# A change to a kernel

A Trainium2 kernel in raw Bass. Each change is traced through the code before it is run; then its result is given, and at the end why.

## The inputs

From the reference program:

~~~python
D_MODEL = 1024
BATCH = 1
SEQ = 1024
DEPTH = 1
N_MIXERS = 2
POOL_EXPAND = 2
D_POOL = POOL_EXPAND * D_MODEL
POOL_WINDOWS = (2, 4, 8, 16)
N_POOL_GROUPS = len(POOL_WINDOWS)
POOL_GROUP = D_POOL // N_POOL_GROUPS
HEAD_DIM = 64
N_HEADS = D_MODEL // HEAD_DIM
N_KV = 4
HPG = N_HEADS // N_KV
D_ATT = N_HEADS * HEAD_DIM
D_KV = N_KV * HEAD_DIM
N_BRANCH = 3
CMP_BLOCK = 32
CMP_STRIDE = 16
CMP_HIDDEN = 4 * HEAD_DIM
SEL_BLOCK = 64
SEL_TOPN = 8
WINDOW = 256
Q_BLOCK = 64
NSA_SPLITS = (D_ATT, D_KV, D_KV, D_KV, D_KV, D_KV, D_KV, D_ATT, N_BRANCH * N_HEADS)
NSA_VALUE_SLOTS = (2, 4, 6)
D_NSA_IN = sum(NSA_SPLITS)
N_POOL_LAYERS = (DEPTH + N_MIXERS - 1) // N_MIXERS
N_NSA_LAYERS = DEPTH // N_MIXERS
DN_ALPHA = (2.0 * DEPTH) ** 0.25
DN_BETA = (8.0 * DEPTH) ** -0.25
LN_EPS = 1e-5
NEG_INF = -1e30
FORCE_SCORE = 1e9
DEPTH_2 = 2
GRID_W = 64
CTX_LEN = 256
N_HEADS_2 = D_MODEL // HEAD_DIM
A_KV_HEADS = 4
A_GROUPS = N_HEADS_2 // A_KV_HEADS
A_WINDOW = 128
A_BLOCK = 128
def setup_inputs(seed=0):
    out = dict(first_inputs(seed))
    for name, value in second_inputs(seed + 1).items():
        if name != "x":
            out[name + "_2"] = value
    return out
def setup_inputs(seed=0):
    import zlib
    import numpy as np
    out = dict(_drawn_inputs(seed))
    spreads = {}
    factors = {'ln_b': 2.734,
     'pool_scale': 79.561,
     'b_ada_2': 8.0,
     'a_sink_2': 44.691,
     'b_rel_bias_2': 4.474,
     'ctx_2': 2.864}
    for name, (base, spread) in spreads.items():
        noise = np.random.default_rng([zlib.crc32(name.encode()), seed]).standard_normal(out[name].shape)
        drawn = base * np.exp(spread * noise) if base else spread * noise
        out[name] = __import__('jax').numpy.asarray(drawn.astype(out[name].dtype))
    for name, factor in factors.items():
        out[name] = (out[name] * factor).astype(out[name].dtype)
    return out
~~~

## The kernel

This version passes the check below. Parts that the changes do not touch are left out, as marked.

~~~python
from collections import namedtuple
from contextlib import ExitStack
import numpy as np
import concourse.bass as bass
from concourse import mybir
F32 = mybir.dt.float32
F32R = mybir.dt.float32r
ALU = mybir.AluOpType
ACT = mybir.ActivationFunctionType
P = 128
D = 1024
S = 1024
C = 256
TC = S + C
KT = D // P
HALF = 512
UNIT = KT * P
HD = 64
HEADS = 16
PAIRS = HEADS // 2
# ... lines 21 to 25 left out
NO_MAX = 3e38
SLOTS = 4
GROUPS = 4
WINDOWS = (2, 4, 8, 16)
PAD = 16
W_SLOTS = 3
L1_UNITS = 14
L1_CHUNKS = 8 * 2 + 2 * 4 + 4 * 4
ADA_UNITS = 48
# ... lines 35 to 37 left out
A_UNIT = GROUPS * L1_UNITS + 4
AO_UNIT = A_UNIT + 20
B_UNIT = AO_UNIT + OUT_UNITS[0]
BO_UNIT = B_UNIT + 4 * PAIRS
# ... lines 42 to 48 left out
LAT_CHUNKS = [(0, HALF), (HALF, HALF)]
ALL_CHUNKS = LAT_CHUNKS + [(S, C)]
MOD_ORDER = ((2, 0, 1), (0, 2, 1))
# ... lines 52 to 57 left out
GRID = 64
ROWS = S // GRID
KEY_COL = (0, 8, 24, 32)
COL_TYPE = (0, 1, 1, 2)
KEY_ROWS, KEY_COLS = 12, 32
LAT_KEYS = KEY_ROWS * KEY_COLS
KEYS = LAT_KEYS + C
KEY_TILES = KEYS // P
TAB_R, TAB_C = 23, 63
# ... lines 67 to 70 left out
TILES = (S // P + C // P, S // P)
TILE0 = (0, PAIRS * TILES[0])
# ... lines 73 to 75 left out
STAGED = PAIRS - 2
# ... lines 77 to 86 left out
def lay_out(layer, unit, index):
    turns = ([(0, 4), (4, 4), (8, 2)], [(0, 4), (4, 4), (8, 4), (12, 4), (16, 2)])[layer]
    stages = []
    for stage in PLANS[layer]:
        row = []
        for kind, pair in stage:
            if kind == "t":
                row += [Chunk(0, kind, pair, n, None, t0, tn, 0, tn) for n, (t0, tn) in enumerate(turns)]
            else:
                spans = LAT_CHUNKS if layer == 1 and kind in "qg" else ALL_CHUNKS
                row += [Chunk(0, kind, pair, n, unit, t0, tn, 0, KT) for n, (t0, tn) in enumerate(spans)]
# ... lines 98 to 113 stand in the diff
B_CHUNK = AO_CHUNK + len(AO_CHUNKS)
B_STAGES, BO_CHUNK = lay_out(1, B_UNIT, B_CHUNK)
# ... lines 116 to 121 stand in the diff
def residual_counts():
    place, count = {}, [0, 0]
    for groups in RES:
        for i, group in enumerate(groups):
            count[i % 2] += 16 * len(group)
            place.update((c.index, (i % 2, count[i % 2])) for c in group)
    return place
RES_PLACE = residual_counts()
CHUNKS = tuple({part: sorted((c for c in row if (c.kind, c.pair) == part), key=lambda c: c.n)
                for row, stage in zip(rows, plan) for part in stage} for rows, plan in zip(STAGES, PLANS))
# ... lines 132 to 148 left out
    for row in A_STAGES + B_STAGES + [AO_CHUNKS, BO_CHUNKS]:
# ... lines 150 to 153 left out
def in_parts(row, parts):
    cost = [(c, k, c.tn * 0.00134 if c.kind != "t" else 0.11) for c in row for k in range(c.steps)]
    total, past = sum(t for _, _, t in cost), 0.0
    cut = [[] for _ in range(parts)]
    for c, k, t in cost:
        part = cut[min(parts - 1, int((past + t / 2) / total * parts))]
        past += t
        if part and part[-1][0] is c:
            part[-1] = (c, part[-1][1], k + 1)
        else:
            part.append((c, k, k + 1))
    return cut
# ... lines 166 to 174 stand in the diff
    parts, last = PARTS[0][pair], TILES[0] - 1
    times = {}
    for n, part in enumerate(parts):
        for c in ended(part):
            if c.kind in "qk" and c.n == 1:
                times[c.kind, c.pair] = tuple(min(n + d, last) for d in (1, 3, 4))
    return times
def rope_count(n):
    return n + 1 if n < 2 else 2 * n
class Chain:
    def __init__(self, eng, sem):
        self.eng, self.sem, self.base = eng, sem, 0
    def __call__(self, ins):
        ins.then_inc(self.sem, 1)
        self.base += 1
        self.eng.wait_ge(self.sem, self.base)
def build(nc, a):
    ctx = ExitStack()
    sems = {}
    def sem(name):
        sems[name] = ctx.enter_context(nc.semaphore(name))
        return sems[name]
# ... lines 197 to 206 left out
        return nc.alloc_sbuf_tensor_at(name, shape, dt, offset=where)
    w_hi = sb("w_hi", [P, W_SLOTS, UNIT], F32R)
    w_lo_at = at[0]
    w_lo = sb("w_lo", [P, W_SLOTS, UNIT], F32R)
# ... lines 211 to 216 left out
    ada = sb("ada", [P, ADA_UNITS, 2])
# ... lines 218 to 252 left out
    u_hi = sb("u_hi", [P, KT, TC], F32R)
    u_lo_at = at[0]
    u_lo = sb("u_lo", [P, KT, TC], F32R)
# ... lines 256 to 260 left out
    g_row = sb("g_row", [P, D], offset=after_u + 40960)
    b_row = sb("b_row", [P, D], offset=after_u + 45056)
# ... lines 263 to 273 left out
    y_buf = (a_y, b_y)
    y_all = sb("y_all", [P, KT, TC], offset=u_lo_at)
# ... lines 276 to 298 left out
    early = (sb("early0", [P, 2, TC], offset=after_u), sb("early1", [P, 2, S], offset=bk0_at))
# ... lines 300 to 303 left out
    def bank(n, count=1):
        return psum[:, n * HALF:(n + count) * HALF]
# ... lines 306 to 308 left out
    ps_pt = [bank(4), bank(5)]
    ps_out = bank(3)[:, HALF - P:HALF]
    ps_rows = [bank(2 * n, 2) for n in range(ROW_SLOTS)]
    ps_back = bank(4, 2)
    c_silu = [bank(2 * who, 2) for who in range(2)]
    ada_products = bank(4, 2)
    residual = [nc.dram_tensor(f"residual{n}", [KT, P, TC if n == 0 else S], F32, kind="Internal").ap()
                for n in range(2)]
    staged = [nc.dram_tensor(f"staged{n}", [STAGED, P, TC if n == 0 else S], F32, kind="Internal").ap()
              for n in range(2)]
# ... lines 319 to 324 stand in the diff
    u_first = sem("u_first")
    x_hi_done, x_split, x_scaled, c_ready = sem("x_hi_done"), sem("x_split"), sem("x_scaled"), sem("c_ready")
    u_used, m_split, g_hi_done, g_split = sem("u_used"), sem("m_split"), sem("g_hi_done"), sem("g_split")
    ln_var, ln_rstd = sem("ln_var"), sem("ln_rstd")
    ln_turned, ln_scaled, ln_norm, ln_back, ln_stored = sem("ln_turned"), sem("ln_scaled"), sem("ln_norm"), sem("ln_back"), sem("ln_stored")
    par_ready = sem("par_ready")
    mod_done, mod_split = sem("mod_done"), sem("mod_split")
    res_ready, res_stored = sem("res_ready"), sem("res_stored")
    res_loaded = [sem("res_loaded0"), sem("res_loaded1")]
    early_loaded = sem("early_loaded")
    rope_loaded, mask_loaded, rows_loaded = sem("rope_loaded"), sem("mask_loaded"), sem("rows_loaded")
    rope_turned, rope_scaled = sem("rope_turned"), sem("rope_scaled")
    rope_added, rows_hi = sem("rope_added"), sem("rows_hi")
    q_split, k_split, b_hi_done = sem("q_split"), sem("k_split"), sem("b_hi_done")
    tab_loaded, bias_ready = sem("tab_loaded"), sem("bias_ready")
    score_done, logit_done, prob_done = sem("score_done"), sem("logit_done"), sem("prob_done")
    rec_done, prob_scaled = sem("rec_done"), sem("prob_scaled")
# ... lines 342 to 347 stand in the diff
    dve_step, pool_step = sem("dve_step"), sem("pool_step")
    block = ctx.enter_context(nc.Block())
    def start_at_one(eng, ready, value, signals):
        for s in signals:
            eng.wait_ge(ready, value).then_inc(s, 1)
    def after(eng, signal, count):
        return eng.wait_ge(signal, count + 1)
    def consumed(eng, c):
        after(eng, pj_free[c.index % 2], c.index // 2 + 1)
# ... lines 357 to 385 left out
        pair, t = divmod(g - TILE0[layer], TILES[layer])
# ... lines 387 to 392 left out
    def y_spans(layer):
        return ((ALL_CHUNKS[0], ALL_CHUNKS[2], ALL_CHUNKS[1]), LAT_CHUNKS)[layer]
    def mod_count(layer, ch):
        return len(MODS[0]) * layer + KT * (MOD_ORDER[layer].index(ch) + 1)
    def load_tab(sp, j, h):
        table = a["bias_tab"][bass.ds(2 * j + h, 1)]
        runs = bass.AP(tensor=table.tensor, offset=table.offset, ap=[[TAB_C, 8], [1, 16], [1, TAB_RUN]])
        sp.dma_start(tab[h][:, 0:TAB_RUN], runs).then_inc(tab_loaded, 16)
    @block.sync
    def _(sp):
# ... lines 403 to 408 stand in the diff
            after(sp, ada_done, n)
            sp.dma_start(w_ada[:, :], a["w_ada"][n]).then_inc(ada_loaded, 16)
        for k in range(KT):
            if k < W_SLOTS:
                load_unit(k)
            sp.dma_start(act_buf[:, k, 0:S], a["x_t"][:, k, :]).then_inc(x_loaded[k], 16)
        load_ada(0)
        for g in range(GROUPS):
            for u in range(L1_UNITS + (4 if g == GROUPS - 1 else 0)):
# ... lines 418 to 422 left out
                if g == GROUPS - 1 and u == 9:
                    sp.wait_ge(g_split, 8 * GROUPS)
                    sp.dma_start(act_buf[:, :, S:TC], a["ctx_t"]).then_inc(ctx_loaded, 16)
        for dst, src in ((rope_cos, "rope_cos"), (rope_sin, "rope_sin")):
            sp.dma_start(dst[:, :], a[src]).then_inc(rope_loaded, 16)
        load_unit(A_UNIT + 2)
        def store_residual(layer, n):
            t0, tn = ALL_CHUNKS[MOD_ORDER[layer][n]] if layer == 0 else LAT_CHUNKS[n]
            sp.wait_ge(res_ready, KT * (3 * layer + n + 1))
            sp.dma_start(residual[layer][:, :, t0:t0 + tn].rearrange("k p n -> p k n"), act_buf[:, :, t0:t0 + tn]).then_inc(res_stored, 16)
        def store_y(layer, pair):
# ... lines 434 to 444 stand in the diff
                sp.dma_start(early[layer][:, o, :], residual[layer][o]).then_inc(early_loaded, 16)
        def load_res(layer, i):
            for c in RES[layer][i]:
                sp.dma_start(res[:, i % 2, c.t0:c.t0 + c.tn], residual[layer][c.pair, :, c.t0:c.t0 + c.tn]).then_inc(
                    res_loaded[i % 2], 16)
        def store_out(i):
            sp.wait_ge(out_ready, i + 1)
            sp.dma_start(a["out"][i], out_tile[:, i % OUT_SLOTS, :]).then_inc(out_stored[i % OUT_SLOTS], 16)
        def store_last():
            i = S // P - 1
            for h in range(2):
                half = slice(h * HALF, (h + 1) * HALF)
                sp.wait_ge(last_ready, h + 1)
                sp.dma_start(a["out"][i, :, half], out_tile[:, i % OUT_SLOTS, half]).then_inc(out_stored[i % OUT_SLOTS], 16)
        def load_out(layer):
# ... lines 460 to 465 stand in the diff
                    load_unit(unit + W_SLOTS)
                if done >= 0 and done + 2 < len(RES[layer]):
                    for c in RES[layer][done]:
                        consumed(sp, c)
                    load_res(layer, done + 2)
                if layer == 1 and n >= KT + 2:
                    store_out(n - KT - 2)
        for n in range(3):
            store_residual(0, n)
        load_unit(A_UNIT + 3)
        sp.wait_ge(res_stored, 16 * 3)
        sp.dma_start(a_mask[:, :], a["a_mask"]).then_inc(mask_loaded, 16)
        for n in range(A_UNIT + 4, A_UNIT + 4 + 3):
# ... lines 479 to 490 stand in the diff
        store_residual(1, 0)
        load_unit(B_UNIT + W_SLOTS)
        store_residual(1, 1)
        for n in range(B_UNIT + 1, B_UNIT + 4):
            load_unit(n + W_SLOTS)
        for j in range(PAIRS - 1):
            n = B_UNIT + 4 * (j + 1) + W_SLOTS
            load_unit(n)
            load_unit(n + 1)
            sp.wait_ge(bias_ready, (j + 1) * (2 * B_BUILDS))
# ... lines 501 to 514 stand in the diff
        store_last()
        for s in range(OUT_SLOTS):
            sp.wait_ge(out_stored[s], 16 * (S // P // OUT_SLOTS + (s == OUT_SLOTS - 1)))
        sp.wait_ge(res_stored, 16 * 5)
        sp.wait_ge(y_stored, 16 * 2 * STAGED)
    @block.gpsimd
    def _(pool):
        step = Chain(pool, pool_step)
        def split(n):
            slot = n % W_SLOTS
            pool.wait_ge(w_loaded[slot], 16 * (n // W_SLOTS + 1))
            pool.tensor_copy(w_hi[:, slot, :], w_raw[:, slot, :]).then_inc(w_hi_done, 1)
            pool.wait_ge(w_hi_done, n + 1)
            pool.tensor_tensor(w_lo[:, slot, :], w_raw[:, slot, :], w_hi[:, slot, :].bitcast(F32),
                               ALU.subtract).then_inc(w_split, 1)
        def residuals(layer, ch):
            t0, tn = ALL_CHUNKS[ch]
            for k in range(KT):
                pool.wait_ge(mod_done, mod_count(layer, ch) - KT + k + 1)
                x = act_buf[:, k, t0:t0 + tn]
                if ch == 2:
                    ins = pool.tensor_scalar(x, x, ALPHA_2, None, ALU.mult)
                else:
                    ins = pool.tensor_scalar(x, x, par[:, 4 + 6 * layer, k:k + 1], par[:, 5 + 6 * layer, k:k + 1],
                                             ALU.mult, ALU.add)
                ins.then_inc(res_ready, 1)
# ... lines 541 to 557 left out
        split(A_UNIT + 1)
        root(0, 4)
        root(0, 5)
        split(A_UNIT + 2)
        root(0, 6)
        root(0, 7)
        def rope(kind, pair):
            n, raw = ROPES.index((kind, pair)), a_raw[kind, pair]
            pool.wait_ge(rope_turned, n + 1)
            pool.tensor_tensor(a_swap[:, :], a_swap[:, :], rope_sin[:, :], ALU.mult).then_inc(rope_scaled, 1)
# ... lines 568 to 582 stand in the diff
        pool.wait_ge(rope_loaded, 16 * 2)
        for j in range(PAIRS):
# ... lines 585 to 596 stand in the diff
        for n in range(AO_UNIT + W_SLOTS, AO_UNIT + KT + W_SLOTS):
            split(n)
        for i in range(6):
            root(1, i)
            split(AO_UNIT + KT + W_SLOTS + i)
        root(1, 6)
        root(1, 7)
        split(B_UNIT + 2)
# ... lines 605 to 607 left out
        def bias_tile(j, b):
            half, kind, slot = b // 3, b % 3, b % 2
# ... lines 610 to 612 left out
            for h in range(2):
                back, tile = LAST_BIAS_USE[b]
                pool.wait_ge(logit_done, (j - back) * B_STEPS + (STEP0[1] + 2 * tile + h + 1))
                src = tab[h][:, :].rearrange("p (r c) -> p r c", c=TAB_C)
                src = src[:, r0 - KEY_ROWS + 1:r0 + 1, c0 - KEY_COLS + 1:c0 + 1][:, ::-1, ::-1]
                dst = bias[:, h, slot, 0:LAT_KEYS].rearrange("p (r c) -> p r c", c=KEY_COLS)
# ... lines 619 to 621 left out
                pool.tensor_tensor(dst, dst, rm, ALU.add).then_inc(bias_ready, 1)
# ... lines 623 to 630 left out
        for j in range(PAIRS):
            n, more = B_UNIT + 4 * (j + 1), j + 1 < PAIRS
            bias_tile(j, 2)
            if more:
                split(n + W_SLOTS)
            if not more:
                split_y(1, 0, 1)
            bias_tile(j, 3)
            if not more:
                split_y(1, 2, 3, 4)
            bias_tile(j, 4)
            if more:
# ... lines 643 to 653 stand in the diff
            pool.tensor_tensor(out, out, b_row[:, :], ALU.add).then_inc(out_ready, 1)
        for n in range(BO_UNIT + W_SLOTS, BO_UNIT + KT + W_SLOTS):
            split(n)
        pool.wait_ge(rows_loaded, 16 * 2)
        root(2, 0)
        split(BO_UNIT + KT + W_SLOTS)
        root(2, 1)
        add_row(0)
        split(BO_UNIT + KT + W_SLOTS + 1)
# ... lines 663 to 666 left out
    def _(pe):
        def product(out, w, x, first, last):
            (wh, wl), (xh, xl) = w, x
            pe.matmul(out, wh, xh, start=first, stop=False)
            pe.matmul(out, wh, xl, start=False, stop=False)
            return pe.matmul(out, wl, xh, start=False, stop=last)
# ... lines 673 to 689 left out
        def dense(c, unit, w0, xs, kts, h, low=None):
            slot, out, t = unit % W_SLOTS, pj[c % 2], slice(h * HALF, (h + 1) * HALF)
            pe.wait_ge(w_split, unit + 1)
# ... lines 693 to 698 left out
            mm.then_inc(pj_done, 1)
        def as_loaded():
            order = [(n, k) for k0 in (0, 3) for n in range(2) for k in range(k0, k0 + 3)] + [(n, k) for k in (6, 7) for n in range(2)]
            for n, k in order:
# ... lines 703 to 705 left out
                for h in range(2):
# ... lines 707 to 709 left out
                    if k == KT - 1:
                        mm.then_inc(pj_done, 1)
        as_loaded()
        for g in range(GROUPS):
            unit = g * L1_UNITS
# ... lines 715 to 742 left out
        def work(layer, part):
            for c, lo, hi in part:
                out = pj[c.index % 2]
                if lo == 0:
                    after(pe, pj_free[c.index % 2], c.index // 2)
                    if c.unit is not None:
                        pe.wait_ge(w_split, c.unit + 1)
                if c.kind == "t":
                    rows = a_raw["v", c.pair] if layer == 0 else b_vt
                    if lo == 0:
                        for v in CHUNKS[layer]["v", c.pair]:
                            consumed(pe, v)
                    for t in range(c.t0 + lo, c.t0 + hi):
                        mm = pe.transpose(out[:, (t - c.t0) * P:(t - c.t0 + 1) * P], rows[:, t * P:(t + 1) * P], ident[:, :])
                else:
                    slot = c.unit % W_SLOTS
                    for n in range(lo, hi):
                        k = c.k0 + n
                        w = slice(k * P, (k + 1) * P)
                        mm = product(out[:, 0:c.tn], (w_hi[:, slot, w], w_lo[:, slot, w]),
                                     (u_hi[:, k, c.t0:c.t0 + c.tn], u_lo[:, k, c.t0:c.t0 + c.tn]), n == 0, n == c.steps - 1)
                if hi == c.steps:
                    mm.then_inc(pj_done, 1)
        def scores(layer, g):
# ... lines 767 to 776 left out
            if layer == 0:
                spans = [(c, n, lambda k, k0=k0, n=n: k[:, k0:k0 + n]) for c, k0, n in a_tile(t)[1]]
            else:
                spans = [(0, LAT_KEYS, lambda k: b_window(k[:, 0:S], t // 4, t % 4)), (LAT_KEYS, C, lambda k: k[:, S:TC])]
            for m, (q, k) in enumerate(((qh, kh), (qh, kl), (ql, kh))):
                for c, n, keys in spans:
                    for h in range(2):
                        r = slice(h * HD, (h + 1) * HD)
                        if m == 0 and h == 1 and c == KEYS - C and g >= 3:
                            pe.wait_ge(gated, g - 2)
# ... lines 787 to 813 left out
        def outputs(layer, g):
# ... lines 815 to 817 left out
            if g:
                pe.wait_ge(gated, g)
            pe.wait_ge(logit_done, min(s + 6, STEP0[layer] + 2 * PAIRS * TILES[layer]))
# ... lines 821 to 833 left out
        def project(layer, row, n, lo=0, hi=KT):
# ... lines 835 to 889 left out
            rest_of_start(1, 3)
        def attention(layer):
            first, end = TILE0[layer], TILE0[layer] + PAIRS * TILES[layer]
            for g in range(first, end):
                pair, t, _ = steps_of(layer, g)
                if g + 1 < end:
                    scores(layer, g + 1)
# ... lines 897 to 902 stand in the diff
                            pe.wait_ge(y_split_pool, len(below))
                        work(layer, [part])
                else:
                    work(layer, PARTS[layer][pair][t])
                if g > first:
                    outputs(layer, g - 1)
# ... lines 909 to 923 stand in the diff
            whole = [c for c in OUTS[layer] if c.kind == "o"]
            for i, c in enumerate(AGAIN[layer]):
                work(layer, [(c, 0, KT)])
                if i == 0:
                    for l in whole:
                        if l.pair == KT - 1 and l.n != 1:
                            consumed(pe, l)
# ... lines 931 to 948 left out
    def _(act):
# ... lines 950 to 953 left out
        for dst, src in loads:
            act.dma_start(dst, src).then_inc(const_loaded, 16)
        def wait_chunk(c):
            act.wait_ge(pj_done, c + 1)
# ... lines 958 to 965 left out
        for g in range(GROUPS):
            for i in range(4):
# ... lines 968 to 971 left out
                for h in range(2):
                    wait_chunk(l1_chunk(g, "u", i, h))
                    src, signal = (ps_first[h], u_first) if g == 0 and i == 1 else (pj[h], pj_free[h])
                    act.activation(u_pad[i % 2][:, PAD + h * HALF:PAD + (h + 1) * HALF], src, ACT.Copy).then_inc(signal, 1)
# ... lines 976 to 988 left out
        def modulate(layer, ch, *ks):
            t0, tn = ALL_CHUNKS[ch]
            q = 6 * layer + (2 if ch == 2 else 0)
            for k in ks:
# ... lines 993 to 998 left out
                act.activation(u_hi[:, k, t0:t0 + tn], x, ACT.Identity, scale=f, bias=o).then_inc(mod_done, 1)
# ... lines 1000 to 1013 left out
        def take(layer, c):
            span, src = slice(c.t0, c.t0 + c.tn), pj[c.index % 2][:, 0:c.tn]
            if c.kind in "tpo":
                return
            act.wait_ge(pj_done, c.index + 1)
            if c.kind == "g":
                y = y_buf[layer][c.pair % 2]
                if c.n == 0 and c.pair >= 2:
                    act.wait_ge(y_stored, 16 * (STAGED * layer + c.pair - 1))
                elif c.n == 0 and c.pair == 0:
                    act.wait_ge(res_stored, 16 * (3 + 2 * layer))
                act.activation(y[:, span], src, ACT.Tanh, scale=0.5).then_inc(gate_tanh, 1)
            elif layer == 0:
# ... lines 1027 to 1031 left out
                act.activation(raw[:, span], src, ACT.Copy, scale=Q_SCALE if c.kind == "q" else 1.0).then_inc(
                    pj_free[c.index % 2], 1)
            elif c.kind == "q":
                hi = bq[c.pair % 2][0]
                act.activation(hi[:, span].rearrange("p (b r c) -> p b r c", b=4, r=8),
                               src.rearrange("p (r b c) -> p b r c", b=4, r=8), ACT.Copy).then_inc(b_hi_done, 1)
            elif c.kind == "k":
                act.activation(bk[c.pair % 2][0][:, span], src, ACT.Copy, scale=Q_SCALE).then_inc(b_hi_done, 1)
            else:
                if c.n == 0 and c.pair == 1:
                    act.wait_ge(pj_done, CHUNKS[1]["t", 0][-1].index + 1)
                elif c.n == 0 and c.pair:
                    act.wait_ge(pt_done, STEP0[1] + 2 * ((c.pair - 2) * TILES[1] + V_TILE) + 18 // V_TURNS)
                if c.n < 2:
                    for cb in range(4):
                        dst = b_vt[:, cb * HALF + c.n * C:cb * HALF + (c.n + 1) * C].rearrange("p (r c) -> p r c", c=KEY_COLS)
                        ins = act.activation(dst, src.rearrange("p (r c) -> p r c", c=GRID)[
                            :, :, KEY_COL[cb]:KEY_COL[cb] + KEY_COLS], ACT.Copy)
                else:
                    ins = act.activation(b_vt[:, 16 * P:18 * P], src, ACT.Copy)
                ins.then_inc(pj_free[c.index % 2], 1)
# ... lines 1053 to 1125 left out
        def attention(layer):
            first, end = TILE0[layer], TILE0[layer] + PAIRS * TILES[layer]
            for g in range(first, end):
                pair, t, _ = steps_of(layer, g)
                more = g + 1 < end
# ... lines 1131 to 1179 left out
    def _(dve):
# ... lines 1181 to 1189 left out
        def window(g, i):
# ... lines 1191 to 1197 left out
            src, lo, sh = u, 0, 1
            for n in range(g + 1):
                dst = win[n % 2]
                lo += sh
                step(dve.tensor_tensor(dst[:, lo:PAD + S], src[:, lo:PAD + S], src[:, lo - sh:PAD + S - sh], ALU.add))
                src, sh = dst, 2 * sh
# ... lines 1204 to 1211 left out
        def modulation(n):
            dve.wait_ge(ada_loaded, 16 * (n + 1))
            dve.wait_ge(c_ready, 2)
            for who in range(2):
                ins = dve.tensor_tensor_reduce(ada_products, w_ada[:, :], c_silu[who], 1.0, b_ada[:, n:n + 1], ALU.mult, ALU.add,
# ... lines 1217 to 1290 left out
        def scales(n):
            s = n % ROW_SLOTS
            dve.wait_ge(ln_rstd, n + 1)
            dve.tensor_scalar(neg_mean[:, s:s + 1], mean_var[:, s, 0:1], rstd[:, s:s + 1], -1.0, ALU.mult,
                              ALU.mult).then_inc(ln_scaled, 1)
        def normalise(ln, i):
# ... lines 1297 to 1302 left out
            dve.tensor_scalar(by_halves(x_hat[:, n % 2, :]), from_halves(ps_rows[s]), mean_var[:, s, 0:1], rstd[:, s:s + 1], ALU.subtract,
                              ALU.mult).then_inc(ln_norm, 1)
        def low_part(layer, ch, *ks):
            t0, tn = ALL_CHUNKS[ch]
            for k in ks:
                n = mod_count(layer, ch) - KT + k
                dve.wait_ge(mod_done, n + 1)
                dve.tensor_tensor(u_lo[:, k, t0:t0 + tn], u_tmp[:, n % MOD_SLOTS, 0:tn], u_hi[:, k, t0:t0 + tn].bitcast(F32),
                                  ALU.subtract).then_inc(mod_split, 1)
        def normalise_last(i):
            n, place = LN0[2] + i, i % 2
            if i == 0:
                dve.wait_ge(rows_loaded, 16 * 2)
# ... lines 1316 to 1319 left out
            if i < S // P - 1:
                dve.tensor_tensor(out, x_hat[:, place, :], g_row[:, :], ALU.mult).then_inc(out_scaled, 1)
                return
            for h in range(2):
                half = slice(h * HALF, (h + 1) * HALF)
                step(dve.tensor_tensor(out[:, half], x_hat[:, place, half], g_row[:, half], ALU.mult))
                dve.tensor_tensor(out[:, half], out[:, half], b_row[:, half], ALU.add).then_inc(last_ready, 1)
# ... lines 1327 to 1336 left out
        def add_rope(kind, pair):
            raw = a_raw[kind, pair]
            dve.wait_ge(rope_scaled, rope_count(ROPES.index((kind, pair))))
            ins = dve.tensor_tensor(raw[:, 0:S], raw[:, 0:S], a_swap[:, :], ALU.add)
            if (kind, pair) in ROPES[:2]:
                ins.then_inc(rope_added, 1)
                dve.wait_ge(rope_added, ROPES.index((kind, pair)) + 1)
            else:
                step(ins)
        def low_rows(kind):
            raw, (hi, lo) = a_raw[kind, 0], (aq if kind == "q" else ak)[0]
            dve.wait_ge(rows_hi, "kq".index(kind) + 1)
            dve.tensor_tensor(lo[:, :], raw[:, :], hi[:, :].bitcast(F32), ALU.subtract).then_inc(
                q_split if kind == "q" else k_split, 1)
        def split_rows(kind, pair):
# ... lines 1352 to 1355 left out
            dve.tensor_tensor(lo[:, :], raw[:, :], hi[:, :].bitcast(F32), ALU.subtract).then_inc(
# ... lines 1357 to 1365 left out
        def take(layer, c):
            span, src, free = slice(c.t0, c.t0 + c.tn), pj[c.index % 2][:, 0:c.tn], pj_free[c.index % 2]
            if c.kind == "p":
                residual_sum(layer, c)
            elif c.kind == "t":
                dve.wait_ge(pj_done, c.index + 1)
# ... lines 1372 to 1374 left out
            elif c.kind == "g":
                dve.wait_ge(gate_tanh, GATE_COUNT[c.index])
                y = y_buf[layer][c.pair % 2][:, span]
                dve.scalar_tensor_tensor(y, y, 1.0, src, ALU.add, ALU.mult).then_inc(free, 1)
            elif layer == 1 and c.kind == "q":
                dve.wait_ge(b_hi_done, HI_COUNT[c.index])
                hi, lo = (x[:, span].rearrange("p (b r c) -> p b r c", b=4, r=8) for x in bq[c.pair % 2])
                dve.tensor_tensor(lo, src.rearrange("p (r b c) -> p b r c", b=4, r=8), hi.bitcast(F32),
                                  ALU.subtract).then_inc(free, 1)
            elif layer == 1 and c.kind == "k":
                dve.wait_ge(b_hi_done, HI_COUNT[c.index])
                hi, lo = (x[:, span] for x in bk[c.pair % 2])
                dve.scalar_tensor_tensor(lo, src, Q_SCALE, hi.bitcast(F32), ALU.mult, ALU.subtract).then_inc(free, 1)
        def logit(layer, g, h):
# ... lines 1389 to 1393 left out
            if layer == 0:
                start, m0 = sink_neg[:, 2 * pair + h:2 * pair + h + 1], a_tile(t)[3]
                add = a_mask[:, m0:m0 + KEYS - c0]
                if t < 2:
                    step(dve.tensor_copy(logits[n][:, KEYS + 1:KEYS + 2], start))
            else:
                b = 3 * (t // 4) + COL_TYPE[t % 4]
                start, add = NO_MAX, bias[:, h, b % 2, :]
                dve.wait_ge(bias_ready, pair * (2 * B_BUILDS) + (2 * b + h + 1))
            dve.wait_ge(score_done, s + 1)
            dve.tensor_tensor_reduce(logits[n][:, c0 + 1:KEYS + 1], ps_score[h][:, P + c0:P + KEYS], add, -1.0,
                                     start, ALU.add, ALU.min, neg_max[:, n:n + 1]).then_inc(logit_done, 1)
# ... lines 1406 to 1419 left out
                    "p (t d) -> p t d", d=HD))
            dve.tensor_copy(prob_t[:, g % 2, h, 0:n, HD:P], ps_pt[1][:, 0:n * HD].rearrange("p (t q) -> p t q", q=HD)).then_inc(pt_dve, 1)
        def gate_output(layer, g):
            pair, t, _ = steps_of(layer, g)
            consumed(dve, CHUNKS[layer]["g", pair][t // 4])
            dve.wait_ge(pv_done, g + 1)
            out, y = ps_out, y_tile(layer, y_buf[layer][pair % 2], t)
            if layer == 1:
# ... lines 1428 to 1437 stand in the diff
            for c in row[n:]:
                if c is last_gate:
                    dve.wait_ge(res_stored, 16 * (3 + 2 * layer))
                    if layer == 0:
                        dve.wait_ge(mask_loaded, 16)
                    for h in range(2):
                        logit(layer, TILE0[layer], h)
                    for h in range(2):
                        invert(TILE0[layer], h)
# ... lines 1447 to 1476 left out
        def attention(layer):
            first, end = TILE0[layer], TILE0[layer] + PAIRS * TILES[layer]
            for g in range(first, end):
                pair, t, _ = steps_of(layer, g)
                more = g + 1 < end
                if g > first:
                    take_probs(layer, g - 1, 1)
                if more:
                    logit(layer, g + 1, 0)
                take_probs(layer, g, 0)
                if more:
                    logit(layer, g + 1, 1)
                    invert(g + 1, 0)
                    invert(g + 1, 1)
                if pair == PAIRS - 1:
# ... lines 1492 to 1497 stand in the diff
                    take(layer, c)
                if g > first:
                    gate_output(layer, g - 1)
            take_probs(layer, end - 1, 1)
            gate_output(layer, end - 1)
            for n in range(len(y_spans(layer))):
                low_y(layer, KT - 1, n)
        def residual_sum(layer, c):
            o, span = c.pair, slice(c.t0, c.t0 + c.tn)
            add = out = early[layer][:, o % 2, span]
            if c.kind == "p":
                dve.wait_ge(early_loaded, 32 * (layer + 1))
            else:
                out = act_buf[:, o, span]
            if c.kind == "o":
# ... lines 1513 to 1524 stand in the diff
                    normalise(1, i - 1)
                if layer == 1 and i >= 2:
                    normalise_last(i - 2)
                if layer == 1 and i:
                    statistics(LN0[2] + i - 1)
                if layer == 0 and i == 5:
                    low_part(1, 0, 0, 1)
                residual_sum(layer, c)
# ... lines 1533 to 1568 left out
def weight_units(w_in, w_grp, w_out, a_in, a_out, b_in, b_out):
    units, span = [], np.arange(P)
    width = GROUPS * HALF
# ... lines 1572 to 1576 left out
    pairs = np.concatenate([pair_heads(jj) for jj in range(PAIRS)])
    for kind, n in (part for stage in A_PLAN for part in stage):
# ... lines 1579 to 1585 left out
    for kind, j in (part for stage in B_PLAN for part in stage):
# ... lines 1587 to 1598 left out
def shape_tables():
# ... lines 1600 to 1605 left out
    for half in range(2):
        first = np.clip(8 * half + rr - 4, 0, ROWS - 8)[:, None]
        key = 4 * half + np.arange(KEY_ROWS)
        row_mask[:, half] = np.where((key >= first) & (key < first + 8), 0, MASKED)
    col_mask = np.zeros((P, 3, KEY_COLS))
    for kind, cb in enumerate((0, 1, 3)):
        first = np.clip(cb * 16 + qq - 8, 0, GRID - 16)[:, None]
        key = KEY_COL[cb] + np.arange(KEY_COLS)
# ... lines 1614 to 1616 left out
    before, behind = (np.where(seen, 0, MASKED) for seen in (col[None] >= p[:, None], col[None] <= p[:, None]))
# ... lines 1618 to 1653 left out
~~~

## The check

Each version is built for the chip and then run in the instruction-level simulator with its race detector on. The run must end, and the outputs must be finite and agree with the reference within bounds. A version can fail by a data race, a semaphore race, a deadlock, NaN or inf, wrong values, a read of memory that it has not written, or a refusal by the build. The simulator fills memory that was never written with NaN and refuses most reads of bytes that still belong to an earlier tile. The race detector takes semaphore waits and drains, with what follows from them, as order. Queue order serves between TensorE's matmuls and transposes, except in the row-tile case below; on another engine it does not order a compute instruction's write after an earlier compute instruction's read, whatever the distance. It also counts as data races, when nothing orders them, two engines on one PSUM bank and 32-partition quadrant, reads included; two matmuls from different row tiles of one tiling mode into one bank and quadrant; and two Pool instructions in which different Q7 cores both read or both write the same 16 partitions, the cores being counted from each operand's start partition. A wait on an engine's compute instruction covers its earlier compute instructions. Most reads of SBUF or PSUM bytes last written under another tensor's name are refused, padding included.

## Change 1, to the kernel above

~~~diff
--- before.py
+++ after.py
@@ -98,16 +98,19 @@
                 unit += 1
         if not stages:
             row.sort(key=lambda c: STARTS[layer].index((c.kind, c.n)))
+        row.sort(key=lambda c: (c.kind, c.pair, c.n) == ("g", PAIRS - 1, 1))
         stages.append([c._replace(index=index + n) for n, c in enumerate(row)])
         index += len(row)
     return stages, index
 def out_chunks(layer, unit, index):
     early, first = ((0, 2), (0, 1))[layer], ((0, 2), (0,))[layer]
     row = [("p", o, n, o, 0, KT - 1) for o in range(2) for n in early] + [("o", 2, n, 2, 0, KT) for n in first]
-    row += [("r", o, n, o, KT - 1, 1) for o in range(2) for n in early] + [("o", 2, 1, 2, 0, KT)]
+    row += [("o", 2, 1, 2, 0, KT)]
     row += [("o", o, n, o, 0, KT) for o in range(3, KT) for n in first]
     row += [("o", o, 1, KT + i, 0, KT) for i, o in enumerate(OUT_AGAIN[layer])]
     return [Chunk(index + i, kind, o, n, unit + u, *ALL_CHUNKS[n], k0, steps) for i, (kind, o, n, u, k0, steps) in enumerate(row)]
+def last_steps(layer):
+    return [c._replace(index=4 * layer + i, kind="r", k0=KT - 1, steps=1) for i, c in enumerate(EARLY[layer])]
 A_CHUNK = GROUPS * L1_CHUNKS
 A_STAGES, AO_CHUNK = lay_out(0, A_UNIT, A_CHUNK)
 AO_CHUNKS = out_chunks(0, AO_UNIT, AO_CHUNK)
@@ -116,6 +119,8 @@
 BO_CHUNKS = out_chunks(1, BO_UNIT, BO_CHUNK)
 STAGES, OUTS = (A_STAGES, B_STAGES), (AO_CHUNKS, BO_CHUNKS)
 EARLY = tuple([c for c in row if c.kind == "p"] for row in OUTS)
+LAST = tuple(last_steps(layer) for layer in range(2))
+LAST_END = {c.unit: c.index + 1 for row in LAST for c in row}
 AGAIN = tuple(row[-len(again):] for row, again in zip(OUTS, OUT_AGAIN))
 RES = tuple([[c for c in row if c.kind == "o" and c.unit == u] for u in sorted({c.unit for c in row if c.kind == "o"})]
             for row in OUTS)
@@ -166,9 +171,15 @@
 def early_parts(layer):
     a0, a1, b0, b1 = EARLY[layer]
     third = OUTS[layer][4]
-    parts = [[], [], [], [(a0, 0, 3), (a1, 0, 3)], [(a0, 3, 5), (a1, 3, 5)], [(a0, 5, 7), (a1, 5, 7)]]
-    return parts + ([[(b0, 0, 5)], [(b0, 5, 7), (b1, 0, 7)], [(third, 0, 4)], [(third, 4, 7)]], [[(b0, 0, 7)], [(b1, 0, 7)]])[layer]
-PARTS = tuple([in_parts(row, TILES[layer]) for row in STAGES[layer][1:]] + [early_parts(layer)] for layer in range(2))
+    late = STAGES[layer][-1][-1]
+    parts = [[(late, 0, 3)], [(late, 3, 6)], [(late, 6, 8)]]
+    parts += [[(a0, 0, 3), (a1, 0, 3)], [(a0, 3, 5), (a1, 3, 5)], [(a0, 5, 7), (a1, 5, 7)]]
+    return parts + ([[(b0, 0, 5)], [(b0, 5, 7), (b1, 0, 7)], [(third, 0, 4)], [(third, 4, 7)]],
+                    [[(b0, 0, 4)], [(b0, 4, 7), (b1, 0, 7)]])[layer]
+PARTS = tuple([in_parts(row, TILES[layer]) for row in STAGES[layer][1:-1]] + [in_parts(STAGES[layer][-1][:-1], TILES[layer])]
+              + [early_parts(layer)] for layer in range(2))
+Y_FIRST = (((0, HALF), (S, C)), ((0, HALF),))
+Y_LOADS = (16 * len(Y_FIRST[0]), 16 * (len(Y_FIRST[0]) + len(Y_FIRST[1])))
 def ended(part):
     return [c for c, _, hi in part if hi == c.steps]
 def rope_times(pair):
@@ -319,6 +330,7 @@
     w_loaded = [sem(f"w_loaded{n}") for n in range(W_SLOTS)]
     w_hi_done, w_split = sem("w_hi_done"), sem("w_split")
     ada_loaded, ada_done = sem("ada_loaded"), sem("ada_done")
+    last_done = sem("last_done")
     pj_done, pj_free = sem("pj_done"), [sem("pj_free0"), sem("pj_free1")]
     const_loaded, ctx_loaded = sem("const_loaded"), sem("ctx_loaded")
     x_loaded = [sem(f"x_loaded{k}") for k in range(KT)]
@@ -342,6 +354,7 @@
     pt_done, pt_act, pt_dve = sem("pt_done"), sem("pt_act"), sem("pt_dve")
     pv_done, gate_tanh, gated = sem("pv_done"), sem("gate_tanh"), sem("gated")
     y_stored, y_loaded = sem("y_stored"), [sem(f"y_loaded{k}") for k in range(STAGED)]
+    y_more, y_late_hi, y_late = [sem(f"y_more{k}") for k in range(STAGED)], sem("y_late_hi"), sem("y_late")
     y_hi_done, y_split, y_split_pool = sem("y_hi_done"), sem("y_split"), sem("y_split_pool")
     out_scaled, out_ready, last_ready = sem("out_scaled"), sem("out_ready"), sem("last_ready")
     out_stored = [sem(f"out_stored{s}") for s in range(OUT_SLOTS)]
@@ -403,6 +416,8 @@
         def load_unit(n):
             if n >= W_SLOTS:
                 sp.wait_ge(pj_done, UNIT_END[n - W_SLOTS])
+            if n - W_SLOTS in LAST_END:
+                sp.wait_ge(last_done, LAST_END[n - W_SLOTS])
             slot = n % W_SLOTS
             sp.dma_start(w_raw[:, slot, :], a["weights"][UNIT_SRC[n]]).then_inc(w_loaded[slot], 16)
         def load_ada(n):
@@ -434,11 +449,12 @@
             sp.wait_ge(gated, TILE0[layer] + (pair + 1) * TILES[layer])
             buf = y_buf[layer][pair % 2]
             sp.dma_start(staged[layer][pair], buf[:, :]).then_inc(y_stored, 16)
-        def load_y(layer):
-            sp.wait_ge(pj_done, (AO_CHUNK, BO_CHUNK)[layer])
+        def load_y(layer, loaded, spans, chunks):
+            sp.wait_ge(pj_done, chunks)
             sp.wait_ge(y_stored, 16 * STAGED * (layer + 1))
             for k in range(STAGED):
-                sp.dma_start(y_all[:, k, 0:(TC, S)[layer]], staged[layer][k]).then_inc(y_loaded[k], 16)
+                for t0, tn in spans:
+                    sp.dma_start(y_all[:, k, t0:t0 + tn], staged[layer][k, :, t0:t0 + tn]).then_inc(loaded[k], 16)
         def load_early(layer):
             sp.wait_ge(logit_done, STEP0[layer] + 2 * (PAIRS - 1) * TILES[layer])
             for o in range(2):
@@ -460,6 +476,10 @@
             sp.wait_ge(logit_done, STEP0[layer] + 2 * PAIRS * TILES[layer])
             for n in range(2):
                 load_res(layer, n)
+            if layer == 1:
+                sp.wait_ge(gated, TILE0[1] + PAIRS * TILES[1])
+                for dst, src in ((g_row, "ln_g3"), (b_row, "ln_b3")):
+                    sp.dma_start(dst[:, :], bass.AP(tensor=a[src].tensor, offset=0, ap=[[0, P], [1, D]])).then_inc(rows_loaded, 16)
             for n in range(OUT_UNITS[layer]):
                 unit, done = (AO_UNIT, BO_UNIT)[layer] + n, n - 2
                 if unit + W_SLOTS < ALL_UNITS:
@@ -479,12 +499,14 @@
             load_unit(n)
         for j in range(PAIRS - 1):
             for kind, pair in A_PLAN[j + 1]:
-                if kind != "t":
+                if kind != "t" and (kind, pair) != ("g", PAIRS - 1):
                     load_unit(CHUNKS[0][kind, pair][0].unit + W_SLOTS)
             if j < STAGED:
                 store_y(0, j)
-        load_y(0)
+        load_y(0, y_loaded, Y_FIRST[0], AO_CHUNK - 1)
         load_early(0)
+        load_unit(AO_UNIT + 2)
+        load_y(0, y_more, LAT_CHUNKS[1:], AO_CHUNK)
         for h in range(2):
             load_tab(sp, 0, h)
         load_out(0)
@@ -501,14 +523,13 @@
             for h in range(2):
                 load_tab(sp, j + 1, h)
             load_unit(n + 2)
-            load_unit(n + 3)
             if j < STAGED:
+                load_unit(n + 3)
                 store_y(1, j)
-        load_y(1)
+        load_y(1, y_loaded, Y_FIRST[1], BO_CHUNK - 1)
         load_early(1)
-        sp.wait_ge(gated, TILE0[1] + PAIRS * TILES[1])
-        for dst, src in ((g_row, "ln_g3"), (b_row, "ln_b3")):
-            sp.dma_start(dst[:, :], bass.AP(tensor=a[src].tensor, offset=0, ap=[[0, P], [1, D]])).then_inc(rows_loaded, 16)
+        load_unit(BO_UNIT + 2)
+        load_y(1, y_more, LAT_CHUNKS[1:], BO_CHUNK)
         load_out(1)
         for i in range(3, S // P - 1):
             store_out(i)
@@ -568,15 +589,24 @@
             if pair:
                 pool.tensor_tensor(raw[:, 0:S], raw[:, 0:S], rope_cos[:, :], ALU.mult).then_inc(rope_scaled, 1)
         def split_y(layer, *pairs):
-            width = (TC, S)[layer]
             for k in pairs:
                 if k < STAGED:
-                    pool.wait_ge(y_loaded[k], 16 * (layer + 1))
-                    y = y_all[:, k, 0:width]
+                    pool.wait_ge(y_loaded[k], Y_LOADS[layer])
                 else:
                     pool.wait_ge(gated, TILE0[layer] + (k + 1) * TILES[layer])
-                    y = y_buf[layer][k % 2][:, :]
-                pool.tensor_copy(u_hi[:, k, 0:width], y).then_inc(y_hi_done, 1)
+                    pool.wait_ge(pj_done, (AO_CHUNK, BO_CHUNK)[layer] - 1)
+                src = y_all[:, k, :] if k < STAGED else y_buf[layer][k % 2]
+                for t0, tn in Y_FIRST[layer]:
+                    ins = pool.tensor_copy(u_hi[:, k, t0:t0 + tn], src[:, t0:t0 + tn])
+                ins.then_inc(y_hi_done, 1)
+        def split_late(layer, *pairs):
+            for k in pairs:
+                if k < STAGED:
+                    pool.wait_ge(y_more[k], 16 * (layer + 1))
+                else:
+                    pool.wait_ge(pj_done, (AO_CHUNK, BO_CHUNK)[layer])
+                src = y_all[:, k, HALF:S] if k < STAGED else y_buf[layer][k % 2][:, HALF:S]
+                pool.tensor_copy(u_hi[:, k, HALF:S], src).then_inc(y_late_hi, 1)
         pool.wait_ge(par_ready, 2)
         for ch in MOD_ORDER[0]:
             residuals(0, ch)
@@ -585,12 +615,17 @@
             for kind, pair in A_PLAN[j]:
                 if kind in "qk":
                     rope(kind, pair)
-                if kind != "t":
+                if kind != "t" and (kind, pair) != ("g", PAIRS - 1):
                     split(CHUNKS[0][kind, pair][0].unit + W_SLOTS)
         split_y(0, *range(PAIRS - 1))
         for k in POOL_LOW[0]:
             pool.wait_ge(y_hi_done, k + 1)
-            pool.tensor_tensor(u_lo[:, k, :], y_all[:, k, :], u_hi[:, k, :].bitcast(F32), ALU.subtract).then_inc(y_split_pool, 1)
+            for t0, tn in Y_FIRST[0]:
+                ins = pool.tensor_tensor(u_lo[:, k, t0:t0 + tn], y_all[:, k, t0:t0 + tn], u_hi[:, k, t0:t0 + tn].bitcast(F32),
+                                         ALU.subtract)
+            ins.then_inc(y_split_pool, 1)
+        split(AO_UNIT + 2)
+        split_late(0, *range(KT - 1))
         pool.wait_ge(gated, TILE0[1])
         pool.memset(bias[:, :, :, LAT_KEYS:KEYS], 0.0).then_inc(pool_step, 1)
         step.base += 1
@@ -643,11 +678,16 @@
                 split(n + 1 + W_SLOTS)
             else:
                 split_y(1, 5, 6)
+                split_late(1, 0, 1, 2, 3)
             bias_tile(j, 5)
+            if not more:
+                split_late(1, 4, 5, 6)
+                split(BO_UNIT + 2)
             if more:
                 split(n + 2 + W_SLOTS)
                 first_bias(j + 1)
-                split(n + 3 + W_SLOTS)
+                if j + 2 < PAIRS:
+                    split(n + 3 + W_SLOTS)
         def add_row(t):
             pool.wait_ge(out_scaled, t + 1)
             out = out_tile[:, t % OUT_SLOTS, :]
@@ -897,6 +937,13 @@
                 turn_probs(layer, g, 0)
                 if pair == PAIRS - 1:
                     for part in PARTS[layer][pair][t]:
+                        if part[0].kind == "g":
+                            work(layer, [part])
+                            continue
+                        if part[0].n == 1:
+                            pe.wait_ge(y_late, (KT - 1) * layer + part[2])
+                            work(layer, [part])
+                            continue
                         below = [k for k in POOL_LOW[layer] if k < part[2]]
                         pe.wait_ge(y_split, LOW_COUNT[0] * layer + part[2] - len(below))
                         if below:
@@ -909,15 +956,27 @@
                 turn_probs(layer, g, 1)
             outputs(layer, end - 1)
         def last_pair_there(layer, c):
+            if c.t0 == HALF:
+                pe.wait_ge(y_late, (KT - 1) * (layer + 1))
             pe.wait_ge(y_split, LOW_COUNT[0] * layer + KT - len(POOL_LOW[layer]) + [t0 for t0, _ in y_spans(layer)].index(c.t0))
+        def last_step(layer, c):
+            last_pair_there(layer, c)
+            consumed(pe, EARLY[layer][c.index % 4])
+            slot, w = c.unit % W_SLOTS, slice(c.k0 * P, (c.k0 + 1) * P)
+            product(bank(c.index % 4)[:, 0:c.tn], (w_hi[:, slot, w], w_lo[:, slot, w]),
+                    (u_hi[:, c.k0, c.t0:c.t0 + c.tn], u_lo[:, c.k0, c.t0:c.t0 + c.tn]), True, True).then_inc(last_done, 1)
         def output_projection(layer):
             n = len(EARLY[layer])
             third = OUTS[layer][n:n + (2, 1)[layer]]
             for c in third[1 - layer:]:
                 work(layer, [(c, 0, KT - 1)])
+            for c in LAST[layer][:2]:
+                last_step(layer, c)
             for c in third:
                 last_pair_there(layer, c)
                 work(layer, [(c, KT - 1, KT)])
+            for c in LAST[layer][2:]:
+                last_step(layer, c)
             for c in OUTS[layer][n + len(third):-len(AGAIN[layer])]:
                 last_pair_there(layer, c)
                 work(layer, [(c, 0, c.steps)])
@@ -1428,10 +1487,15 @@
                 out = out.rearrange("p (r c) -> p r c", c=16)
             dve.scalar_tensor_tensor(y, out, 0.5, y, ALU.mult, ALU.mult).then_inc(gated, 1)
         def low_y(layer, k, n=0):
-            t0, tn = y_spans(layer)[n] if k == KT - 1 else (0, (TC, S)[layer])
             dve.wait_ge(y_hi_done, (KT - 1 + len(ALL_CHUNKS)) * layer + k + n + 1)
-            src = y_all[:, k, t0:t0 + tn] if k < STAGED else y_buf[layer][k % 2][:, t0:t0 + tn]
-            dve.tensor_tensor(u_lo[:, k, t0:t0 + tn], src, u_hi[:, k, t0:t0 + tn].bitcast(F32), ALU.subtract).then_inc(y_split, 1)
+            src = y_all[:, k, :] if k < STAGED else y_buf[layer][k % 2]
+            for t0, tn in Y_FIRST[layer] if k < KT - 1 else y_spans(layer)[n:n + 1]:
+                ins = dve.tensor_tensor(u_lo[:, k, t0:t0 + tn], src[:, t0:t0 + tn], u_hi[:, k, t0:t0 + tn].bitcast(F32), ALU.subtract)
+            ins.then_inc(y_split, 1)
+        def low_late(layer, k):
+            dve.wait_ge(y_late_hi, (KT - 1) * layer + k + 1)
+            src = y_all[:, k, HALF:S] if k < STAGED else y_buf[layer][k % 2][:, HALF:S]
+            dve.tensor_tensor(u_lo[:, k, HALF:S], src, u_hi[:, k, HALF:S].bitcast(F32), ALU.subtract).then_inc(y_late, 1)
         def rest_of_start(layer, n):
             row = STAGES[layer][0]
             last_gate = [c for c in row if c.kind == "g"][-1]
@@ -1492,6 +1556,9 @@
                     lows = ({1: (0,), 2: (2,), 3: (4,), 4: (6,)}, {1: (0,), 2: (1, 2), 3: (3, 4), 4: (5, 6)})[layer]
                     for k in lows.get(t, ()):
                         low_y(layer, k)
+                    late = ({5: (0,), 6: (1, 2), 7: (3, 4), 8: (5, 6)}, {5: (0, 1, 2, 3), 6: (4, 5, 6)})[layer]
+                    for k in late.get(t, ()):
+                        low_late(layer, k)
                 if layer == 0:
                     rope_due(pair, t)
                 for c in ended(PARTS[layer][pair][t]):
@@ -1513,12 +1580,20 @@
                 place, count = RES_PLACE[c.index]
                 dve.wait_ge(res_loaded[place], count)
                 add = res[:, place, span]
+            g = ada[:, 24 * layer + 16 + o, c.n // 2:c.n // 2 + 1]
+            if c.kind == "r":
+                dve.wait_ge(last_done, c.index + 1)
+                dve.scalar_tensor_tensor(out, bank(c.index % 4)[:, 0:c.tn], g, add, ALU.mult, ALU.add)
+                return
             dve.wait_ge(pj_done, c.index + 1)
-            g = ada[:, 24 * layer + 16 + o, c.n // 2:c.n // 2 + 1]
             dve.scalar_tensor_tensor(out, pj[c.index % 2][:, 0:c.tn], g, add, ALU.mult, ALU.add).then_inc(pj_free[c.index % 2], 1)
         def output_sums(layer):
             dve.wait_ge(y_split, sum(LOW_COUNT[:layer + 1]))
-            for c in OUTS[layer][len(EARLY[layer]):-len(AGAIN[layer])]:
+            n = len(EARLY[layer])
+            third = OUTS[layer][n:n + (2, 1)[layer]]
+            for c in LAST[layer][:2] + third + LAST[layer][2:]:
+                residual_sum(layer, c)
+            for c in OUTS[layer][n + len(third):-len(AGAIN[layer])]:
                 residual_sum(layer, c)
             for i, c in enumerate(AGAIN[layer]):
                 if layer == 0 and i:
~~~

### Trace

1. The diff in order:
   - `lay_out` moves chunk ("g", 7, 1) to the end of its stage.
   - `out_chunks` drops the "r" rows. `last_steps`, `LAST` and `LAST_END` recreate them off the pj chain, in banks 0 to 3.
   - `early_parts` gives tiles 0 to 2 to `late` and reshapes layer 1's last two. `PARTS`, `Y_FIRST` and `Y_LOADS` follow.
   - New semaphores: `last_done`, `y_more[k]`, `y_late_hi`, `y_late`.
   - sync: `load_unit` gains a wait, `load_y` is split by spans, the row loads move into `load_out`, and unit loads are reordered.
   - Pool: `split_y` is narrowed, `split_late` is added, and splits are reordered.
   - PE: the attention branches on part kind and on n == 1; `last_step` is added.
   - DVE: `low_y` is narrowed, `low_late` is added with its tile table, and `residual_sum` gets an "r" path.

2. Late gate chunk. `late = STAGES[layer][-1][-1]` is ("g", 7, 1), worked as (0,3), (3,6), (6,8) at tiles 0, 1, 2. It finishes its 8 steps at t = 2. `gate_output` needs it consumed only for t // 4 == 1, so from tile 4. In DVE's loop `ended(...)` takes it at t = 2. The order closes.

3. y staging. `split_y` waits `Y_LOADS` = 32 for layer 0 (2 spans of 16), and 48 for layer 1 (one further 16). The loads on `y_loaded[k]` are 2 in layer 0 and 1 in layer 1, so the counts agree. `y_more[k]` gets 16 per layer, and `split_late` waits 16 * (layer + 1). The second half is loaded after pj_done reaches AO_CHUNK, which includes the late chunk, so u_hi columns 512 to 1023 are no longer being read by it. The first-half loads wait AO_CHUNK - 1, while the late chunk reads only columns 512 to 1023. The y_all bytes overlying u_lo are therefore disjoint too.

4. Weight slots. UNIT_END of the late unit now includes the late chunk. The load of AO_UNIT + 2 or BO_UNIT + 2 is postponed until after `load_early`, and its Pool split likewise. In B the skipped `n + 3` at j = 6 is B_UNIT + 28 + 3 + 3 = BO_UNIT + 2, which agrees. For A the position of the g unit rests on A_PLAN, which is left out.

5. PSUM of `last_step`. The banks are c.index % 4, so 0 to 3, overlapping `ps_rows`, and bank 3 holds `ps_out`. Does anything still read `ps_out`? `last_pair_there` waits for the y_split increments of pair 7, which DVE issues after `gate_output(layer, end - 1)`. That engine's earlier reads are covered. The "r" sum has no increment of its own, but DVE's next pj_free increment comes later on the same engine, and a wait on it covers the read. The later row transposes are in left-out lines.

6. Which chunks do a0, a1, b0, b1 name? The printed line is `for o in range(2) for n in early`, with o outer. For layer 0, early = (0, 2): a0 = (0,0), a1 = (0,2), b0 = (1,0), b1 = (1,2). No n equals 1, so the branch `part[0].n == 1` is never taken there. For layer 1, early = (0, 1): a0 = (o 0, n 0), a1 = (o 0, n 1), b0 = (o 1, n 0), b1 = (o 1, n 1). `EARLY` keeps that row order.

7. Layer 1's last pair, by tile. TILES[1] = 8, and the list has 3 + 3 + 2 = 8 entries.
   - t = 3: (a0, 0, 3), (a1, 0, 3)
   - t = 4: (a0, 3, 5), (a1, 3, 5)
   - t = 5: (a0, 5, 7), (a1, 5, 7)
   - t = 6: (b0, 0, 4)
   - t = 7: (b0, 4, 7), (b1, 0, 7)

   At t = 3 part a1 has n == 1, so PE executes `pe.wait_ge(y_late, (KT - 1) * layer + part[2])` = 7 + 3 = 10.

8. Who raises y_late? Only `low_late` increments it. Layer 0 runs k = 0 at t = 5, (1, 2) at 6, (3, 4) at 7 and (5, 6) at 8, seven in all. Layer 1's table is `{5: (0, 1, 2, 3), 6: (4, 5, 6)}`. Before DVE's iteration t = 5 of pair 7 in layer 1, y_late is therefore 7.

9. Can DVE reach iteration 5 while PE stands in iteration 3? PE's order in iteration 3 is `scores(g + 1)` for tile 4, `turn_probs(g, 0)`, the parts, then `outputs(g - 1)` for tile 2, then `turn_probs(g, 1)`. PE is held in the parts, so tile 2's outputs are not issued. DVE in iteration 3 can do `take_probs` for tile 2, the logits of tile 4 and `take_probs(layer, g, 0)`, then comes to `gate_output(layer, g - 1)`. That contains `dve.wait_ge(pv_done, g + 1)` for tile 2, whose attention output comes from the held `outputs` call. DVE stops in iteration 3, two iterations before the first late low part.

10. Could an earlier count or another engine free it? Pool's `split_late` raises y_late_hi, not y_late. The layer 0 total is exactly 7, and no other call of `low_late` is in the diff. TensorE's queue lets LDWEIGHTS be pulled ahead, but the Trainium skill states that matmuls start and complete in program order, so the outputs behind the wait cannot overtake it. Even if tile 2's output were available, DVE's iteration 4 wants the scores of tile 5, which PE issues in its iteration 4.

11. Does layer 0 have the same cycle? Its early parts need only y_split. For t = 3, `part[2]` = 3, with k = 0 and 2 low on DVE by t = 2 and the others in POOL_LOW as the lists imply. The late parts are awaited through `last_pair_there` in the output projection: y_late >= 7, after attention ended. Layer 0 does not stall there.

12. Other waits in layer 1. `load_out(1)` takes over the row loads, after `gated` at the end of the last tile. Pool's `rows_loaded` wait comes after its loop of eight `BO` splits, and sync issues the rows before the unit loads, so no cycle arises there. `load_unit` waits last_done 1 to 8 for the slots of units o = 0 and 1. Layer 0's LAST units are those same units, and PE issues the last steps before it needs their successors.

13. Forecast: nothing printed up to layer 1 shows a fault, though A_PLAN and the row transposes are unseen. In layer 1's pair 7, tile 3, PE waits for y_late 10 with 7 available, and DVE, which would supply it at tile 5, waits for PE's tile 2 output. This cycle is independent of timing, so a hang is expected.

Verdict before the run: it deadlocks (chance of passing: 3 in 100).

### Result

The version deadlocked.

~~~text
DeadlockException: Deadlock detected!
simulate(): machine quiescent with 18 timeline(s) still parked — deadlock:
  core 0 I-17597: parked on SemWait { wait: SyncWait { sync_type: semaphore, id: 182, ant_name: Some("y_late"), wait_mode: sem_ge_imm, wait_value: Some(10), wait_reg: None }, receive_overhead_ns: 12 }
  core 0 I-1873: parked on SemWait { wait: SyncWait { sync_type: semaphore, id: 101, ant_name: Some("w_loaded1"), wait_mode: sem_ge_imm, wait_value: Some(704), wait_reg: None }, receive_overhead_ns: 35 }
  core 0 I-21231: parked on SemWait { wait: SyncWait { sync_type: semaphore, id: 162, ant_name: Some("pt_done"), wait_mode: sem_ge_imm, wait_value: Some(280), wait_reg: None }, receive_overhead_ns: 4 }
[cut]
~~~

## Trying a fix

Steps 7 to 9 hold this fault: `y_late` at `wait_value` 10 is the wait of a1, chunk ("p", 0, 1), in tile 3 with 7 given. Emitting both n = 0 chunks first makes b0 and b1 the late ones and keeps alternate banks, unlike swapping names in `early_parts`.

~~~diff
--- before.py
+++ after.py
@@ -105,5 +105,6 @@
 def out_chunks(layer, unit, index):
     early, first = ((0, 2), (0, 1))[layer], ((0, 2), (0,))[layer]
-    row = [("p", o, n, o, 0, KT - 1) for o in range(2) for n in early] + [("o", 2, n, 2, 0, KT) for n in first]
+    row = sorted([("p", o, n, o, 0, KT - 1) for o in range(2) for n in early], key=lambda c: c[2] == 1)
+    row += [("o", 2, n, 2, 0, KT) for n in first]
     row += [("o", 2, 1, 2, 0, KT)]
     row += [("o", o, n, o, 0, KT) for o in range(3, KT) for n in first]
~~~

In layer 1 the first n = 1 part is now b0 at tile 6: it waits for 11, which tile 5 supplies, and tile 7 waits for 14, which tile 6 supplies. Layer 0 keeps its order. BO_UNIT + 1 is now needed at tile 3, but Pool splits it before that pair's first bias. The remaining risks are the left-out UNIT_END code and a race in layer 1's output projection that the hang concealed. Chance of passing: 77 in 100.

The patched version passed the check.

The pass bears out the forecast's counts of 11 and 14 for layer 1 and shows no race behind the hang in this check; the patched version was not run on a chip. The patch cures the fault with one reordered list. It keeps the split staging and layer 0's order, gives up no part of the change, and adds no wait. Through `EARLY` it also reorders `LAST[1]`, so `LAST_END` for BO_UNIT becomes 7 instead of 6.

## Why change 1 failed

The rule comes from the code: a semaphore wait must be met by an increment that does not itself stand behind that wait. Here the supplier sits later in DVE's stream than a wait on work that PE issues only afterwards. Before the change no `y_late` wait existed: in layer 1 `low_y` made the whole width of pairs 0 to 6 by t = 4, so the order of the early chunks did not matter for it. The cycle is one of semaphores, so a chip would hang too (not run).

The trace in hindsight. The forecast of a hang was right and so was its cause; steps 7 to 9 decided it, and the patched version's pass agrees.

Two side statements are false. Step 11 says that layer 0's "early parts need only y_split"; the code also has `pe.wait_ge(y_split_pool, len(below))`. Step 12 says "waits last_done 1 to 8"; `LAST_END` keeps one value per unit, the last, so in the failing version 2, 4, 6 and 8.

Step 4 rested on the left-out A_PLAN, step 5 on left-out row transposes, and step 11 on the left-out POOL_LOW. The deadlock showed that layer 0's waits let the run through. The pass of the patched version shows that these places, and the output projection after layer 1's pair 7, hold in the check with the new order.

To carry over. When a change delays part of an operand behind a new semaphore, list for each loop trip the highest count the consumer waits for and the trip in which the producer raises it, per layer, using the real chunk order; the producer's trip must be reachable while the consumer is parked.
